# A change to a kernel

A Trainium2 kernel in Tile. Each change is traced through the code before it is run; then its result is given, and at the end why.

## The inputs

From the reference program:

~~~python
D_MODEL = 1024
BATCH = 1
SEQ = 1024
DEPTH = 1
CHUNK = 64
HEAD_DIM = 64
M_HEADS = 4
R_HEADS = 6
W_HEADS = 6
M_WIDTH = M_HEADS * HEAD_DIM
R_WIDTH = R_HEADS * HEAD_DIM
W_WIDTH = W_HEADS * HEAD_DIM
MIX_WIDTH = M_WIDTH + R_WIDTH + W_WIDTH
CONV_WIDTH = 4
W_LORA = 64
A_LORA = 64
G_LORA = 128
D_FF = -(-8 * D_MODEL // (3 * 256)) * 256
M_COLS = 4 * M_WIDTH + 2 * M_HEADS
R_COLS = 4 * R_WIDTH
W_COLS = 3 * W_WIDTH + W_LORA + A_LORA + G_LORA
P_COLS = M_COLS + R_COLS + W_COLS
RMS_EPS = 1e-6
HEAD_LN_EPS = 1e-5
RWKV_LN_EPS = 64e-5
ROPE_BASE = 10000.0
M_INIT = -1e30
kernel_name = "hybrid_mlstm_retention_rwkv7_trunk"
_first_inputs = setup_inputs
_narrow_inputs = setup_inputs
~~~

The reference program's inputs, by name, type and shape:

~~~text
x: float32 [1, 1024, 1024]
w_in: float32 [1, 1024, 3976]
ln1_g: float32 [1, 1024]
ln2_g: float32 [1, 1024]
lnf_g: float32 [1024]
m_conv: float32 [1, 4, 512]
m_b_i: float32 [1, 4]
m_b_f: float32 [1, 4]
m_ln_g: float32 [1, 256]
rw_mu: float32 [1, 1408]
rw_w0: float32 [1, 384]
rw_w_up: float32 [1, 64, 384]
rw_a0: float32 [1, 384]
rw_a_up: float32 [1, 64, 384]
rw_g_up: float32 [1, 128, 384]
rw_k_k: float32 [1, 384]
rw_k_a: float32 [1, 384]
rw_r_k: float32 [1, 384]
rw_ln_g: float32 [1, 384]
rw_ln_b: float32 [1, 384]
w_out: float32 [1, 1024, 1024]
w_gate: float32 [1, 1024, 2816]
w_up: float32 [1, 1024, 2816]
w_down: float32 [1, 2816, 1024]
~~~

## The kernel

This version passes the check below. Parts that the changes do not touch are left out, as marked.

~~~python
import math
from contextlib import ExitStack
import numpy as np
import concourse.bass as bass
import concourse.tile as tile
from concourse import mybir
from concourse._compat import with_exitstack
F32 = mybir.dt.float32
F32R = mybir.dt.float32r
AF = mybir.ActivationFunctionType
ALU = mybir.AluOpType
AX = mybir.AxisListType
PSUM = bass.MemoryType.PSUM
DRAM = bass.MemoryType.DRAM
P = 128
T = 1024
D = 1024
HF = 512
KT = 8
# ... lines 20 to 26 left out
VEC = {}
# ... lines 28 to 35 left out
CST = {}
# ... lines 37 to 45 left out
def trunk_kernel(ctx: ExitStack, tc: tile.TileContext, a: dict, out: bass.AP):
    nc = tc.nc
    V, S, G, PE, SY = nc.vector, nc.scalar, nc.gpsimd, nc.tensor, nc.sync
    const = ctx.enter_context(tc.tile_pool(name="const", bufs=1))
    act = ctx.enter_context(tc.tile_pool(name="act", bufs=4))
    dram = ctx.enter_context(tc.tile_pool(name="dram", bufs=1, space=DRAM))
    wp = ctx.enter_context(tc.tile_pool(name="wp", bufs=2))
    ev = ctx.enter_context(tc.tile_pool(name="ev", bufs=4))
    ps_a = ctx.enter_context(tc.tile_pool(name="ps_a", bufs=2, space=PSUM))
# ... lines 55 to 58 left out
        return ps_a.tile([P, HF], F32, name="acc", tag="acc")
    def misc_tile():
        return ps_m.tile([P, HF], F32, name="misc", tag="misc")
    def chain_tile():
        return ps_c.tile([P, HF], F32, name="chain", tag="chain")
# ... lines 64 to 66 left out
    SY.dma_start(out=vec, in_=a["vec"])
    def vc(name, i=0):
        lo = VEC[name][0] + i
        return vec[:, lo:lo + 1]
    def cc(name):
        lo, hi = CST[name]
        return cst[:, lo:hi]
    def split_hi(hi, src, scale=1.0):
        S.activation(hi, src, AF.Copy, scale=scale)
    def split_lo(lo, src, hi, eng=None):
        (eng or V).tensor_tensor(lo, src, hi.bitcast(F32), ALU.subtract)
    def w_raw(src):
        raw = wp.tile([P, KT, P], F32, name="wraw", tag="wraw")
# ... lines 80 to 98 stand in the diff
            PE.matmul(ps[:, t:t + 1], lhsT=acc[:, t * P:(t + 1) * P], rhs=ones1, start=True, stop=True)
        ms = pool.tile([P, KT], F32, name="ms", tag=f"ms{tag}")
        V.tensor_scalar(ms[:, :ntt], ps[:, :ntt], 1.0 / D, RMS_EPS, ALU.mult, ALU.add)
        G.tensor_tensor(dst[:, :ntt], ms[:, :ntt], neghalf[:, :ntt], ALU.pow)
    def rms_expand(ps, rstd, t0, n):
        for t in range(n):
            PE.matmul(ps[:, t * P:(t + 1) * P], lhsT=rstd[:, t0 + t:t0 + t + 1].broadcast_to([P, P]),
                      rhs=ident, start=True, stop=True)
    two = (0, 1)
    y_dram = [dram.tile([HF, D], F32, name=f"y_dram{h}", tag=f"y_dram{h}") for h in two]
    gate_dram = [dram.tile([KT, P, HF], F32, name=f"gate_dram{h}", tag=f"gate_dram{h}") for h in two]
    add_dram = [dram.tile([3, P, HF], F32, name=f"add_dram{h}", tag=f"add_dram{h}") for h in two]
    mqk_dram = [dram.tile([4, P, HF], F32, name=f"mqk_dram{h}", tag=f"mqk_dram{h}") for h in two]
    rqk_dram = [dram.tile([6, P, HF], F32, name=f"rqk_dram{h}", tag=f"rqk_dram{h}") for h in two]
    v_dram = [dram.tile([HF, 640], F32, name=f"v_dram{h}", tag=f"v_dram{h}") for h in two]
    GT = const.tile([P, 2, KT, 4], F32, name="GT")
    rstd = const.tile([P, KT], F32, name="rstd_x")
    rdec = const.tile([P, KT, 6], F32, name="rdec")
# ... lines 117 to 126 stand in the diff
            return t[:, 0:HF]
        n = int(np.prod(shape[1:]))
        v = t[:shape[0], 0:n]
        if len(shape) == 3:
# ... lines 131 to 137 stand in the diff
    sqa = [tmp(name="sqa") for _ in two]
    cst = const.tile([P, NCST], F32, name="cst")
    for h in range(2):
        sl = slice(h * HF, (h + 1) * HF)
        for k in range(KT):
            xt = etmp(name="xt")
            SY.dma_start(out=xt, in_=a["xT"][:, k, sl])
# ... lines 145 to 149 left out
            else:
                sq = tmp(name="sq")
# ... lines 152 to 171 left out
    up = sb.tile([P, 384], F32, name="up", tag="up")
    SY.dma_start(out=up, in_=a["wa_up"])
    for h in range(2):
        rms_stats(sb, sqa[h], 4, "a", rstd[:, 4 * h:4 * h + 4])
        ps = misc_tile()
        rms_expand(ps, rstd, 4 * h, 4)
# ... lines 178 to 194 stand in the diff
            else:
                G.tensor_copy(p[:, 0:1], carry)
            evict(ps, h, p[:, 1:HF + 1])
            if h == 0:
                G.tensor_copy(carry, p[:, HF:HF + 1])
# ... lines 200 to 211 stand in the diff
        PE.matmul(pa, lhsT=up[64:128, ch], rhs=wa[h][64:128, :], start=True, stop=True)
        th = tmp(name="th")
        S.activation(th, pa, AF.Tanh, scale=0.5, bias=ha0[:, i:i + 1])
        kk = tmp(name="kk")
        S.activation(kk, k, AF.Copy, scale=vc("k_k", i))
        t1 = tmp(name="t1")
        S.activation(t1, kk, AF.Square)
# ... lines 219 to 227 stand in the diff
        pb = misc_tile()
        PE.matmul(pb, lhsT=cc("bones"), rhs=t1, start=True, stop=True)
        V.tensor_tensor(t1, pb, v, ALU.mult)
        S.activation(t1, t1, AF.Identity, bias=vc("ln_b", i))
        SY.dma_start(out=add_dram[h][i], in_=t1)
        pw = misc_tile()
        PE.matmul(pw, lhsT=up[0:64, ch], rhs=wa[h][0:64, :], start=True, stop=True)
        cs = tmp(name="cs")
        S.activation(cs, pw, AF.Tanh, scale=0.5, bias=hw0[:, i:i + 1])
        V.tensor_scalar(cs, cs, 0.5, 0.5, ALU.mult, ALU.add)
        for z in (slice(0, 256), slice(256, 512)):
            V.tensor_tensor_scan(cs[:, z], data0=cc("reset"), data1=cs[:, z], initial=0.0, op0=ALU.mult, op1=ALU.add)
        er = tmp((P, 8, 65), "er")
        G.memset(er[:, :, 0:1], 1.0)
# ... lines 242 to 247 stand in the diff
                PE.matmul(pe[rows_of(q), t * P:(t + 1) * P],
                          lhsT=rn[:, 2 * t + q:2 * t + q + 1].broadcast_to([P, 64]), rhs=ident,
                          start=True, stop=True)
# ... lines 251 to 257 stand in the diff
            V.tensor_tensor(kb[rows, :, q, :], c3(th)[rows], c3(ek)[rows], ALU.mult)
# ... lines 259 to 264 stand in the diff
                pgm = misc_tile()
                g4 = pgm.rearrange("p (c x) -> p c x", c=4)
                for c in range(4):
                    PE.matmul(g4[:, c, :], lhsT=kb[rows, c0 + c, :, :].rearrange("p a t -> p (a t)"),
                              rhs=E[rows, c0 + c, q, 128:256], start=True, stop=True)
                cs4 = slice(c0, c0 + 4)
                msk = cc("mask_k").unsqueeze(1).broadcast_to([P, 4, 64])
                V.tensor_tensor(E[orow, cs4, q, 192:256], g4[rows, :, 0:64], msk[rows], ALU.mult)
                V.tensor_tensor(E[orow, cs4, q, 128:192], g4[orow, :, 0:64], msk[orow], ALU.mult)
                V.tensor_tensor(E[:, cs4, q, 64:128], g4[:, :, 64:128],
                                cc("mask_r").unsqueeze(1).broadcast_to([P, 4, 64]), ALU.mult)
# ... lines 276 to 281 stand in the diff
            for c in range(4):
                PE.transpose(out=pt[:, c * P:(c + 1) * P], in_=kb[:, c0 + c, :, :].rearrange("p a t -> p (a t)"),
                             identity=ident)
            S.copy(out=E[:, c0:c0 + 4, :, 0:64], in_=pt.rearrange("p (c q d) -> p c q d", c=4, q=2))
        X = sb.tile([P, 8, 2, 64], F32, name="X", tag="X", bufs=2)
        pt = misc_tile()
        for t in range(4):
            PE.transpose(out=pt[:, t * P:(t + 1) * P], in_=v[:, t * P:(t + 1) * P], identity=ident)
        p4 = pt.rearrange("p (t q d) -> p t q d", t=4, q=2)
        S.copy(out=X[64:128, 1::2, 0, :], in_=p4[64:128, :, 0, :])
# ... lines 292 to 350 stand in the diff
                if first:
                    st = sb.tile([P, 64], F32, name="st", tag="st", bufs=2)
                    G.memset(st, 0.0)
                    for q in range(2):
                        G.memset(X[rows_of(q), 0, q, :], 0.0)
                chn = chain_tile()
                pm = sb.tile([P, 64], F32, name="pm", tag="pm", bufs=2)
                for q in range(2):
                    PE.matmul(chn[rows_of(1 - q), 0:64], lhsT=E[:, c, q, 128:192], rhs=X[:, c, q, :],
                              start=True, stop=True)
                V.tensor_copy(pm, chn[:, 0:64])
                for q in range(2):
                    PE.matmul(chn[rows_of(q), 64:128], lhsT=E[rows_of(1 - q), c, q, 192:256], rhs=pm[rows_of(1 - q), :],
                              start=True, stop=True)
                S.copy(out=X[0:64, c, 0, :], in_=chn[0:64, 64:128])
                V.tensor_copy(X[64:128, c, 1, :], chn[64:128, 64:128])
                for q in range(2):
# ... lines 368 to 374 stand in the diff
                        V.scalar_tensor_tensor(nX[d, n, q, :], in0=st[d, :], scalar=dl[d, c:c + 1],
                                               in1=chn[d, 128:192], op0=ALU.mult, op1=ALU.add)
                        G.tensor_copy(nst[d, :], nX[d, n, q, :])
                for q in range(2):
                    d, o = rows_of(q), rows_of(1 - q)
                    PE.matmul(chn[o, 192:256], lhsT=E[:, c, q, 64:128], rhs=X[:, c, q, :], start=True, stop=False)
                    PE.matmul(chn[o, 192:256], lhsT=E[d, c, q, 192:256], rhs=st[d, :], start=False, stop=True)
# ... lines 382 to 400 stand in the diff
                pg = att_tile()
                PE.matmul(pg, lhsT=gup[:, i * P:(i + 1) * P], rhs=s, start=True, stop=True)
# ... lines 403 to 417 stand in the diff
                V.scalar_tensor_tensor(cv, in0=p[:, w:w + HF], scalar=vc("conv", 4 * j + w), in1=cv,
                                       op0=ALU.mult, op1=ALU.add)
            th = etmp(name="mth")
            S.activation(th, cv, AF.Tanh, scale=0.5)
# ... lines 422 to 436 stand in the diff
            los += [lo[:, k, :] for k in range(4)]
        for t in range(KT):
            ps = acc_tile()
            o = ps[:, 0:n]
            h, ts = t // 4, slice((t % 4) * P, (t % 4) * P + P)
            for k in range(KT):
                PE.matmul(o, lhsT=xh[h][:, k, ts], rhs=his[k], start=(k == 0), stop=False)
# ... lines 444 to 465 stand in the diff
            S.activation(th, x, AF.Tanh, scale=0.5)
            V.tensor_scalar(th, th, 0.5, 0.5, ALU.mult, ALU.add)
            if j < 2:
                V.tensor_scalar(th, th, vc("m_ln_g", j), None, ALU.mult)
# ... lines 470 to 475 stand in the diff
    def aw_tile(name):
        return at.tile([P, 768], F32, name=name, tag="aw", bufs=2)
    def av_tile(name):
        return at.tile([P, 384], F32, name=name, tag="av", bufs=2)
    def mlstm_gates():
# ... lines 481 to 488 left out
        V.scalar_tensor_tensor(t0, in0=gf, scalar=-1.0, in1=gf, op0=ALU.mult, op1=ALU.min)
        S.activation(t0, t0, AF.Exp)
        S.activation(t0, t0, AF.Ln, bias=1.0)
        V.scalar_tensor_tensor(t0, in0=gf, scalar=0.0, in1=t0, op0=ALU.min, op1=ALU.subtract)
        V.tensor_tensor_scan(gf, data0=ones, data1=t0, initial=0.0, op0=ALU.mult, op1=ALU.add)
        V.tensor_tensor(gg, gi, gf, ALU.subtract)
        V.tensor_tensor_scan(t1, data0=ones, data1=gg, initial=M_INIT, op0=ALU.mult, op1=ALU.max)
        bl_d = dram.tile([2, 32], F32, name="bl_d", tag="bl_d")
        SY.dma_start(out=bl_d[0].unsqueeze(1), in_=t1[:, P - 1:P])
        SY.dma_start(out=bl_d[1].unsqueeze(1), in_=gf[:, P - 1:P])
# ... lines 499 to 505 left out
        SY.dma_start(out=mp_d.rearrange("(c h) -> h c", h=4), in_=mp[:, 0:8])
        mpl = at.tile([32, 1], F32, name="mpl", tag="mpl")
        SY.dma_start(out=mpl, in_=mp_d.unsqueeze(1))
# ... lines 509 to 512 left out
        SY.dma_start(out=g_d, in_=t1)
        V.tensor_tensor(gf, gf, t1, ALU.add)
        S.activation(gf, gf, AF.Exp, scale=-1.0)
        S.activation(gi, t1, AF.Exp, scale=-1.0, bias=mpl)
        S.activation(t0, gg, AF.Exp, bias=ng)
        V.tensor_scalar(t0, t0, 0.125, None, ALU.mult)
        dec = at.tile([32, 1], F32, name="dec", tag="dec")
        S.activation(dec, mpl, AF.Exp, bias=ng)
        d_d = dram.tile([32], F32, name="d_d", tag="d_d")
        SY.dma_start(out=d_d.unsqueeze(1), in_=dec)
# ... lines 523 to 530 left out
        S.copy(out=tok, in_=pt[:, 0:P].rearrange("p (w c h) -> p w c h", w=4, c=8))
# ... lines 532 to 535 left out
    def mlstm_chunk(c):
        h2, sl = chunk_of(c)
        mq = aq_tile("mq")[:, 0:512].rearrange("p (k t) -> p k t", k=4)
        SY.dma_start(out=mq, in_=mqk_dram[h2][:, :, sl].rearrange("k p t -> p k t"))
        MV = av_tile("MV")[:, 0:260].rearrange("p (h d) -> p h d", h=4)
        G.memset(MV[:, :, 64:65], 1.0)
        SY.dma_start(out=MV[:, :, 0:64], in_=v_dram[h2][sl, 0:256].rearrange("p (h d) -> p h d", d=64))
        w = aw_tile("grep")[:, 0:512].rearrange("p (h t) -> p h t", h=4)
        SY.dma_start(out=w, in_=mg["g_d"][4 * c:4 * c + 4, :].unsqueeze(0).broadcast_to([P, 4, P]))
# ... lines 545 to 550 stand in the diff
            rows = rows_of(q)
            pss = att_tile()
# ... lines 553 to 564 left out
            if c:
                V.tensor_tensor(dst, p4[:, 1], mg["iw"][:, c, q::2].unsqueeze(2).broadcast_to([P, 2, 65]), ALU.mult)
                V.tensor_tensor(dst, dst, p4[:, 0], ALU.add)
# ... lines 568 to 570 left out
        V.scalar_tensor_tensor(dn, in0=hh[:, :, 64], scalar=-1.0, in1=hh[:, :, 64], op0=ALU.mult, op1=ALU.max)
        V.tensor_tensor(dn, dn, mg["emr"][:, c, :], ALU.max)
# ... lines 573 to 578 stand in the diff
        for p in range(2):
            PE.transpose(out=pk[:, p * P:(p + 1) * P], in_=mq[:, 2 + p, :], identity=ident)
        ks = at.tile([P, 384], F32, name="mks", tag="ak")[:, 0:256].rearrange("p (h d) -> p h d", d=64)
        V.tensor_tensor(ks, pk[:, 0:256].rearrange("p (h d) -> p h d", d=64),
                        mg["sw"][:, c, :].unsqueeze(2).broadcast_to([P, 4, 64]), ALU.mult)
        pc = att_tile()
        p3 = pc[:, 0:130].rearrange("p (a e) -> p a e", a=2)
        for p in range(2):
            for q in range(2):
                PE.matmul(p3[rows_of(q), p, :], lhsT=ks[:, 2 * p + q, :], rhs=MV[:, 2 * p + q, :], start=True, stop=True)
        nw = at.tile([P, 2, 65], F32, name="CS", tag="CS", bufs=2)
        if c == 0:
            S.copy(out=nw, in_=p3)
        else:
            for p in range(2):
# ... lines 594 to 599 stand in the diff
        rs = aw_tile("rs")[:, 0:768].rearrange("p (k t) -> p k t", k=6)
        rot = at.tile([P, 2, P], F32, name="rot", tag="rot")
        SY.dma_start(out=rot, in_=a["rot"][:, :, c * P:(c + 1) * P])
        src = rqk_dram[h2][:, :, sl].rearrange("k p t -> p k t")
        SY.dma_start(out=rq, in_=src)
        for b in range(4):
            SY.dma_start(out=rs[b * 32:(b + 1) * 32], in_=src[(b ^ 1) * 32:(b ^ 1) * 32 + 32])
        RV = av_tile("RV")
        SY.dma_start(out=RV, in_=v_dram[h2][sl, 256:640])
# ... lines 609 to 614 stand in the diff
            rows = rows_of(q)
            pss = att_tile()
            for p in range(3):
                PE.matmul(pss[:, p * P:(p + 1) * P], lhsT=rq[rows, 3 + p, :], rhs=rq[rows, p, :], start=True, stop=True)
            V.tensor_tensor(sw[:, q], pss[:, 0:384].rearrange("p (a j) -> p a j", a=3),
                            cc("tri").unsqueeze(1).broadcast_to([P, 3, P]), ALU.mult)
            po = att_tile()
            p3 = po[:, 0:192].rearrange("p (a e) -> p a e", a=3)
            for p in range(3):
                hd = 2 * p + q
                PE.matmul(p3[:, p, :], lhsT=sw[:, q, p, :], rhs=RV[:, hd * 64:hd * 64 + 64], start=True, stop=(c == 0))
                if c:
# ... lines 627 to 632 stand in the diff
        for p in range(3):
            PE.transpose(out=pk[:, p * P:(p + 1) * P], in_=rq[:, 3 + p, :], identity=ident)
        ks = at.tile([P, 384], F32, name="rks", tag="ak")
        S.copy(out=ks, in_=pk[:, 0:384])
        pr = att_tile()
        p3 = pr[:, 0:192].rearrange("p (a e) -> p a e", a=3)
        for p in range(3):
            for q in range(2):
                hd = slice((2 * p + q) * 64, (2 * p + q) * 64 + 64)
                PE.matmul(p3[rows_of(q), p, :], lhsT=ks[:, hd], rhs=RV[:, hd], start=True, stop=True)
        nw = at.tile([P, 3, 64], F32, name="RR", tag="RR", bufs=2)
        if c:
            V.tensor_tensor(nw, p3, RR["t"], ALU.add)
            G.tensor_tensor(nw, nw, cc("cdec").unsqueeze(2).broadcast_to([P, 3, 64]), ALU.mult)
# ... lines 647 to 652 stand in the diff
        SY.dma_start(out=add, in_=add_dram[h2][:, :, sl].rearrange("k p t -> p k t"))
        for j in range(2):
            y = tmp((P, 8, 64), "y")
            SY.dma_start(out=y, in_=y_dram[h2][sl, j * HF:(j + 1) * HF].rearrange("p (h d) -> p h d", d=64))
            gate = etmp(name="gate").rearrange("p (k t) -> p k t", k=4)
            SY.dma_start(out=gate, in_=gate_dram[h2][4 * j:4 * j + 4, :, sl].rearrange("k p t -> p k t"))
            mean = at.tile([P, 8], F32, name="mean", tag="mean", bufs=2)
            V.tensor_reduce(mean, y, AX.X, ALU.add)
            V.tensor_scalar(mean, mean, 1.0 / 64, None, ALU.mult)
            V.tensor_tensor(y, y, mean.unsqueeze(2).broadcast_to([P, 8, 64]), ALU.subtract)
            sq = tmp((P, 8, 64), "ysq")
            S.activation(sq, y, AF.Square)
            var = at.tile([P, 8], F32, name="var", tag="var", bufs=2)
            V.tensor_reduce(var, sq, AX.X, ALU.add)
            V.scalar_tensor_tensor(var, in0=var, scalar=1.0 / 64, in1=cc("eps")[:, 8 * j:8 * j + 8], op0=ALU.mult, op1=ALU.add)
            G.tensor_tensor(var, var, neghalf[:, 0:8], ALU.pow)
            V.tensor_tensor(y, y, var.unsqueeze(2).broadcast_to([P, 8, 64]), ALU.mult)
            pt = att_tile()
            for k in range(4):
                PE.transpose(out=pt[:, k * P:(k + 1) * P], in_=y[:, 2 * k:2 * k + 2, :].rearrange("p a d -> p (a d)"), identity=ident)
            p3 = pt.rearrange("p (k t) -> p k t", k=4)
            yt = tmp((P, 4, P), "yt")
            if j == 0:
                V.tensor_tensor(yt, p3, gate, ALU.mult)
            else:
                V.tensor_tensor(yt[:, 0, :], p3[:, 0], gate[:, 0, :], ALU.mult)
                for i in range(3):
                    V.scalar_tensor_tensor(yt[:, 1 + i, :], in0=p3[:, 1 + i], scalar=vc("ln_g", i), in1=add[:, i, :],
                                           op0=ALU.mult, op1=ALU.add)
                G.tensor_tensor(yt[:, 1:4, :], yt[:, 1:4, :], gate[:, 1:4, :], ALU.mult)
# ... lines 683 to 748 stand in the diff
        for f0 in range(0, FT, GRP):
            ah, al, dh, dl = [], [], [], []
            for f in range(f0, f0 + GRP):
                wg = load_w(a["w_gate"][f])
                wu = load_w(a["w_up"][f])
                a_h = sb.tile([P, 2, HF], F32R, name="a_h", tag="a_h", bufs=4)
                a_l = sb.tile([P, 2, HF], F32R, name="a_l", tag="a_l", bufs=4)
# ... lines 756 to 773 left out
            for h in range(2):
                for d in range(KT):
                    ps = chain_tile()
# ... lines 777 to 781 left out
        for h in range(2):
            sqa = sb.tile([P, HF], F32, name="sqa3", tag="sqa3", bufs=1)
            for k in range(KT):
                if k == 0:
                    S.activation(sqa, x2[h][:, k, :], AF.Square)
                else:
                    sq = etmp(name="sq3")
                    S.activation(sq, x2[h][:, k, :], AF.Square)
                    V.tensor_tensor(sqa, sqa, sq, ALU.add)
            rs = sb.tile([P, 4], F32, name="rsc", tag="rsc")
            rms_stats(sb, sqa, 4, "c", rs)
            pr = misc_tile()
# ... lines 794 to 798 left out
def _constants():
    f = np.float32
    c = np.zeros((P, NCST), f)
    def put(name, val):
        lo, hi = CST[name]
# ... lines 804 to 822 left out
    rot = np.stack([np.concatenate([cos] * 4), np.concatenate([-sin, sin, -sin, sin])], axis=1)
    return c, np.ascontiguousarray(rot, f)
def _layout(inp):
# ... lines 826 to 829 left out
    def tiles(cols):
        return w[:, cols].reshape(KT, P, -1).transpose(1, 0, 2)
    mo, ro, wo = 0, 1032, 2568
# ... lines 833 to 835 left out
    cm += [range(ro + i * P, ro + (i + 1) * P) for i in range(6)]
# ... lines 837 to 843 stand in the diff
    ar["w_out"] = np.ascontiguousarray(g["w_out"][0].reshape(KT, P, KT, P).transpose(2, 1, 0, 3))
    for n in ("w_gate", "w_up"):
        ar[n] = np.ascontiguousarray(g[n][0].reshape(KT, P, FT, P).transpose(2, 1, 0, 3))
    ar["w_down"] = np.ascontiguousarray(g["w_down"][0].reshape(FT, P, KT, P))
    vec = np.zeros((P, NVEC), np.float32)
    def put(name, val):
        lo, hi = VEC[name]
        vec[:, lo:hi] = val
    col = lambda v: v.reshape(-1, P).T
# ... lines 853 to 880 left out
~~~

## The check

Each version is built for the chip and then run in the instruction-level simulator with its race detector on. The run must end, and the outputs must be finite and agree with the reference within bounds. A version can fail by a data race, a semaphore race, a deadlock, NaN or inf, wrong values, a read of memory that it has not written, or a refusal by the build. The simulator fills memory that was never written with NaN and refuses most reads of bytes that still belong to an earlier tile. Tile gives a tile its slot at its first write; tiles of one tag take their slots in the order in which the code first writes them, while other ready work may be reordered; a deadlock over slots is found when the kernel is built.

## Change 1, to the kernel above

~~~diff
--- before.py
+++ after.py
@@ -80,19 +80,44 @@
         SY.dma_start(out=raw, in_=src)
         return raw
     def w_split(raw, eng=None):
-        hi = wp.tile([P, 1056], F32R, name="whi", tag="whi")[:, 0:1024].rearrange("p (k c) -> p k c", k=KT)
-        lo = wp.tile([P, 1056], F32R, name="wlo", tag="wlo")[:, 0:1024].rearrange("p (k c) -> p k c", k=KT)
+        hi = wp.tile([P, 1024], F32R, name="whi", tag="whi").rearrange("p (k c) -> p k c", k=KT)
+        lo = wp.tile([P, 1024], F32R, name="wlo", tag="wlo").rearrange("p (k c) -> p k c", k=KT)
         for ks in (slice(0, 4), slice(4, 8)):
             split_hi(hi[:, ks], raw[:, ks])
             split_lo(lo[:, ks], raw[:, ks], hi[:, ks], eng)
         return hi, lo
     def load_w(src, eng=None):
         return w_split(w_raw(src), eng)
-    def three(ps, hi, lo, xh, xl):
-        for k in range(KT):
+    def three(ps, hi, lo, xh, xl, ks=range(KT)):
+        for k in ks:
             PE.matmul(ps, lhsT=hi[:, k, :], rhs=xh[:, k, :], start=(k == 0), stop=False)
             PE.matmul(ps, lhsT=hi[:, k, :], rhs=xl[:, k, :], start=False, stop=False)
             PE.matmul(ps, lhsT=lo[:, k, :], rhs=xh[:, k, :], start=False, stop=(k == KT - 1))
+    clock, events = [0.0], {}
+    def signal(name, after=0.0):
+        events[name] = clock[0] + after
+    def weave(gens, sharing):
+        live = [[0.0, None, g] for g in gens + sharing]
+        holder = None
+        while live:
+            ready = [math.inf if (holder and s is not holder and s[2] in sharing) else
+                     max(s[0], events.get(s[1], math.inf)) if s[1] else s[0] for s in live]
+            clock[0] = max(clock[0], min(ready))
+            s = next(s for s, r in zip(live, ready) if r <= clock[0])
+            got = next(s[2], None)
+            if s is holder:
+                holder = None
+            if got is None:
+                live.remove(s)
+            elif isinstance(got, str):
+                s[0], s[1] = clock[0], got
+            else:
+                clock[0] += got[0]
+                s[0], s[1] = clock[0] + got[1], None
+                if len(got) == 3:
+                    holder = s
+    HALVES = (range(0, 2), range(2, 4), range(4, 6), range(6, 8))
+    PART = 6 * 0.214
     def rms_stats(pool, acc, ntt, tag, dst):
         ps = misc_tile()
         for t in range(ntt):
@@ -117,10 +142,12 @@
     RS = const.tile([P, T], F32, name="RS")
     def rows_of(q):
         return slice(q * 64, (q + 1) * 64)
+    big = ctx.enter_context(tc.tile_pool(name="big", bufs=2))
     ph1 = ctx.enter_context(ExitStack())
     sb = ph1.enter_context(tc.tile_pool(name="sb", bufs=1, reuse_waits="tile"))
     at = ph1.enter_context(tc.tile_pool(name="at", bufs=1, reuse_waits="tile"))
     NT = 10
+    CHAIN, INV, ATT, LN = 3.2, 0.35, 1.5, 2.0
     def tmp(shape=None, name="t"):
         t = sb.tile([P, 520], F32, name=name, tag="t", bufs=NT)
         if shape is None:
@@ -131,7 +158,7 @@
             v = v.rearrange("p (a b) -> p a b", b=shape[2])
         return v
     def etmp(n=HF, name="e"):
-        return ev.tile([P, 520], F32, name=name, tag="ev")[:, 0:n]
+        return ev.tile([P, 516], F32, name=name, tag="ev")[:, 0:n]
     xh = [act.tile([P, KT, HF], F32R, name="act", tag="act") for _ in two]
     xl = [act.tile([P, KT, HF], F32R, name="act", tag="act") for _ in two]
     raw0 = w_raw(a["w_cm"][0])
@@ -178,17 +205,21 @@
         S.copy(out=RS[:, h * HF:(h + 1) * HF], in_=ps)
     G.tensor_tensor(rdec, rstd.unsqueeze(2).broadcast_to([P, KT, 6]), cc("kdec").unsqueeze(1).broadcast_to([P, KT, 6]),
                     ALU.mult)
-    def proj(idx):
+    def proj(idx, done):
         hi, lo = first_w if idx == 0 else load_w(a["w_cm"][idx], G)
         for h in range(2):
             ps = acc_tile()
-            three(ps, hi, lo, xh[h], xl[h])
-            yield h, ps
+            for ks in HALVES:
+                three(ps, hi, lo, xh[h], xl[h], ks)
+                if ks.stop < KT:
+                    yield PART, 0.0, True
+            done(h, ps)
+            yield (PART, 0.0, True) if h == 0 else (PART, 0.0)
     def evict(ps, h, dst):
         V.tensor_tensor(dst, ps, RS[:, h * HF:(h + 1) * HF], ALU.mult)
-    def shift_mix(idx, alloc_p, alloc_m):
+    def shift_mix(idx, alloc_p, alloc_m, done):
         carry = sb.tile([P, 1], F32, name="carry", tag="carry", bufs=2)
-        for h, ps in proj(idx):
+        def mix(h, ps):
             p = alloc_p()
             if h == 0:
                 G.memset(p[:, 0:1], 0.0)
@@ -200,12 +231,33 @@
             m = alloc_m()
             S.activation(m, p[:, 1:HF + 1], AF.Copy, scale=omu[:, idx:idx + 1])
             V.scalar_tensor_tensor(m, in0=p[:, 0:HF], scalar=vc("mu", idx), in1=m, op0=ALU.mult, op1=ALU.add)
-            yield h, m
+            done(h, m)
+        yield from proj(idx, mix)
     wa = []
-    for h, m in shift_mix(0, lambda: tmp((P, HF + 1), "rp"), lambda: sb.tile([P, HF], F32, name="wa", tag="wa", bufs=2)):
+    def take_wa(h, m):
         S.activation(m[0:64, :], m[0:64, :], AF.Tanh)
         wa.append(m)
+    rkv = {}
+    def rwkv_proj():
+        yield from shift_mix(0, lambda: tmp((P, HF + 1), "rp"), lambda: sb.tile([P, HF], F32, name="wa", tag="wa", bufs=2), take_wa)
+        for i in range(3):
+            if i:
+                yield f"taken{i - 1}"
+            for n, j in (("r", 2), ("k", 5), ("v", 8)):
+                def take(h, m):
+                    rkv[n, i, h] = m
+                    if n == "v":
+                        signal(f"rkv{i}{h}", 1.5)
+                yield from shift_mix(j + i, lambda: tmp((P, HF + 1), "rp"), tmp, take)
     c3 = lambda z: z.rearrange("p (c t) -> p c t", t=64)
+    hv, hv_E = {}, {}
+    def rwkv_prep():
+        for i in range(3):
+            for h in range(2):
+                yield f"rkv{i}{h}"
+                if i:
+                    yield f"chain{i - 1}{h}"
+                yield from rwkv_half(i, h, *(rkv[n, i, h] for n in "rkv"))
     def rwkv_half(i, h, r, k, v):
         ch = slice(i * P, (i + 1) * P)
         pa = misc_tile()
@@ -219,9 +271,10 @@
         pn = misc_tile()
         for t in range(4):
             PE.matmul(pn[:, 2 * t:2 * t + 2], lhsT=t1[:, t * P:(t + 1) * P], rhs=cc("ind"), start=True, stop=True)
-        rn = sb.tile([P, 8], F32, name="rn", tag="rn", bufs=2)
+        rn = sb.tile([P, 8], F32, name="rn", tag="rn")
         V.tensor_scalar(rn, pn[:, 0:8], 1e-24, None, ALU.max)
         G.tensor_tensor(rn, rn, neghalf[:, 0:8], ALU.pow)
+        yield 0.8, 0.0
         S.activation(t1, th, AF.Identity, scale=hka[:, i:i + 1], bias=oka[:, i:i + 1])
         V.tensor_tensor(k, k, t1, ALU.mult)
         V.scalar_tensor_tensor(t1, in0=r, scalar=vc("r_k", i), in1=k, op0=ALU.mult, op1=ALU.mult)
@@ -242,6 +295,9 @@
         S.activation(er[:, :, 1:65], c3(cs), AF.Exp, scale=-EDEC)
         ek = cs
         S.activation(ek, cs, AF.Exp, scale=EDEC)
+        if h:
+            signal(f"taken{i}", 3.0)
+        yield 1.7, 4.0
         pe = misc_tile()
         for t in range(4):
             for q in range(2):
@@ -251,7 +307,7 @@
         V.tensor_tensor(kk, kk, pe, ALU.mult)
         V.tensor_scalar(th, th, -0.5, -0.5, ALU.mult, ALU.add)
         V.tensor_tensor(th, th, kk, ALU.mult)
-        E = sb.tile([P, 8, 2, 256], F32, name="E", tag="E", bufs=2)
+        E = big.tile([P, 8, 2, 256], F32, name="E", tag="E")
         kb = sb.tile([P, 8, 2, 64], F32, name="kb", tag="kb")
         for q in range(2):
             rows = rows_of(q)
@@ -259,6 +315,7 @@
             V.tensor_tensor(kb[rows, :, 1 - q, :], c3(k)[rows], c3(ek)[rows], ALU.mult)
             V.tensor_tensor(E[rows, :, q, 128:192], c3(kk)[rows], er[rows, :, 0:64], ALU.mult)
             V.tensor_tensor(E[rows, :, q, 192:256], c3(r)[rows], er[rows, :, 1:65], ALU.mult)
+        yield 0.9, 4.5
         for q in range(2):
             rows, orow = rows_of(q), rows_of(1 - q)
             for c0 in range(0, 8, 4):
@@ -276,6 +333,9 @@
         dl = sb.tile([P, 8], F32, name="dl", tag="dl", bufs=3)
         G.tensor_copy(dl, er[:, :, 64])
         inv = rwkv_inverse_issue(i, h, E)
+        hv_E[i, h] = E, inv
+        signal(f"ab{i}{h}", 3.0)
+        yield 3.6, 3.0
         V.tensor_tensor(kb, kb, er[:, :, 64:65].unsqueeze(3).broadcast_to([P, 8, 2, 64]), ALU.mult)
         for c0 in range(0, 8, 4):
             pt = misc_tile()
@@ -292,59 +352,76 @@
         S.copy(out=X[0:64, 0::2, 1, :], in_=p4[0:64, :, 1, :])
         V.tensor_copy(X[64:128, 0::2, 0, :], p4[0:64, :, 0, :])
         V.tensor_copy(X[0:64, 1::2, 1, :], p4[64:128, :, 1, :])
-        return dict(E=E, X=X, dl=dl, inv=inv)
+        hv[i, h] = dict(E=E, X=X, dl=dl)
+        signal(f"prep{i}{h}", 1.0)
+        yield 2.7, 1.0
     blk = lambda q, b: slice((1 - q) * 64 + b * 32, (1 - q) * 64 + b * 32 + 32)
     col = lambda b: slice(192 + b * 32, 224 + b * 32)
+    lane = lambda g: slice(32 * g, 32 * g + 32)
     def rwkv_inverse_issue(i, h, E):
         ab_d = dram.tile([2, 2, 8, 32, 32], F32, name="ab_d", tag=f"ab_d{i}{h}")
         for q in range(2):
             for b in range(2):
                 SY.dma_start(out=ab_d[b, q].rearrange("c s t -> s c t"), in_=E[blk(q, b), :, q, col(b)])
-        MN = sb.tile([64, 32, 32], F32, name="MN", tag="MN", bufs=1)
-        R = sb.tile([64, 16, 32], F32, name="R", tag="inv", bufs=2)
-        for g in range(2):
-            SY.dma_start(out=MN[32 * g:32 * g + 32], in_=ab_d.rearrange("b q c s t -> (b q c) s t"))
-        return MN, R
-    def rwkv_inverse(i, h, E, inv):
-        MN, R = inv
-        rt = sb.tile([64, 128], F32, name="rtmp", tag="rtmp")
-        for g in range(2):
-            G.tensor_copy(R[32 * g:32 * g + 32], MN[32 * g:32 * g + 32, g::2, :])
-        for u in range(1, 31):
-            n, w = (u + 1) // 2, 31 - u
-            tv = rt[:, 0:n * w].rearrange("p (s t) -> p s t", t=w)
-            V.tensor_tensor(tv, R[:, 0:n, u:u + 1].broadcast_to([64, n, w]),
-                            MN[:, u:u + 1, u + 1:32].broadcast_to([64, n, w]), ALU.mult)
-            V.tensor_tensor(R[:, 0:n, u + 1:32], R[:, 0:n, u + 1:32], tv, ALU.add)
-        r_d = dram.tile([2, 2, 8, 32, 32], F32, name="r_d", tag=f"r_d{i}{h}")
-        rf = R.rearrange("p s t -> p (s t)")
-        for g in range(2):
-            G.memset(rf[32 * g:32 * g + 32, g::34], 1.0)
-            SY.dma_start(out=r_d.rearrange("b q c (j g) t -> g (b q c) j t", g=2)[g], in_=R[32 * g:32 * g + 32])
-        tq = sb.tile([P, HF], F32, name="tq", tag="inv", bufs=2)
-        T11, Q = (tq[:, z:z + 256].rearrange("p (c t) -> p c t", c=8) for z in (0, 256))
-        pq, pr = misc_tile(), misc_tile()
-        q3, r3 = (z.rearrange("p (c t) -> p c t", c=16) for z in (pq, pr))
-        for q in range(2):
-            for b in range(2):
-                SY.dma_start(out=E[blk(q, b), :, q, col(b)], in_=r_d[b, q].rearrange("c s t -> s c t"))
-            V.transpose(out=T11[blk(q, 0)], in_=E[blk(q, 0), :, q, col(0)])
-        for c in range(8):
-            for q in range(2):
-                PE.matmul(q3[blk(q, 1), c, :], lhsT=E[blk(q, 0), c, q, col(1)], rhs=T11[blk(q, 0), c, :],
-                          start=True, stop=True)
-        for q in range(2):
-            S.copy(out=Q[blk(q, 1)], in_=q3[blk(q, 1), 0:8])
-        for c in range(8):
-            for q in range(2):
-                PE.matmul(r3[blk(q, 0), c, :], lhsT=Q[blk(q, 1), c, :], rhs=E[blk(q, 1), c, q, col(1)],
-                          start=True, stop=True)
-        for q in range(2):
-            S.copy(out=E[blk(q, 0), :, q, col(1)], in_=r3[blk(q, 0), 0:8])
-    def rwkv_chain(i, hv):
+        return ab_d
+    def rwkv_inverse():
+        for i in range(3):
+            for h in range(2):
+                yield f"ab{i}{h}"
+                E, ab_d = hv_E[i, h]
+                MN = sb.tile([P, 32, 32], F32, name="MN", tag="MN")
+                R = sb.tile([P, 8, 32], F32, name="R", tag="R")
+                rt = sb.tile([P, 72], F32, name="rtmp", tag="rtmp")
+                for g in range(4):
+                    SY.dma_start(out=MN[lane(g)], in_=ab_d.rearrange("b q c s t -> (b q c) s t"))
+                for g in range(4):
+                    G.tensor_copy(R[lane(g)], MN[lane(g), g::4, :])
+                yield 0.0, 4.0
+                for u in range(1, 31):
+                    n, w = (u + 3) // 4, 31 - u
+                    tv = rt[:, 0:n * w].rearrange("p (s t) -> p s t", t=w)
+                    V.tensor_tensor(tv, R[:, 0:n, u:u + 1].broadcast_to([P, n, w]),
+                                    MN[:, u:u + 1, u + 1:32].broadcast_to([P, n, w]), ALU.mult)
+                    V.tensor_tensor(R[:, 0:n, u + 1:32], R[:, 0:n, u + 1:32], tv, ALU.add)
+                    yield 0.0, INV
+                r_d = dram.tile([2, 2, 8, 32, 32], F32, name="r_d", tag=f"r_d{i}{h}")
+                rf = R.rearrange("p s t -> p (s t)")
+                for g in range(4):
+                    G.memset(rf[lane(g), g::36], 1.0)
+                    SY.dma_start(out=r_d.rearrange("b q c (j g) t -> g (b q c) j t", g=4)[g], in_=R[lane(g)])
+                tq = sb.tile([P, HF], F32, name="tq", tag="inv", bufs=2)
+                T11, Q = (tq[:, z:z + 256].rearrange("p (c t) -> p c t", c=8) for z in (0, 256))
+                for q in range(2):
+                    for b in range(2):
+                        SY.dma_start(out=E[blk(q, b), :, q, col(b)], in_=r_d[b, q].rearrange("c s t -> s c t"))
+                yield 0.0, 7.0
+                for q in range(2):
+                    V.transpose(out=T11[blk(q, 0)], in_=E[blk(q, 0), :, q, col(0)])
+                pqr = misc_tile()
+                q3, r3 = (pqr[:, z:z + 256].rearrange("p (c t) -> p c t", c=8) for z in (0, 256))
+                for c in range(8):
+                    for q in range(2):
+                        PE.matmul(q3[blk(q, 1), c, :], lhsT=E[blk(q, 0), c, q, col(1)], rhs=T11[blk(q, 0), c, :],
+                                  start=True, stop=True)
+                for q in range(2):
+                    S.copy(out=Q[blk(q, 1)], in_=q3[blk(q, 1)])
+                for c in range(8):
+                    for q in range(2):
+                        PE.matmul(r3[blk(q, 0), c, :], lhsT=Q[blk(q, 1), c, :], rhs=E[blk(q, 1), c, q, col(1)],
+                                  start=True, stop=True)
+                for q in range(2):
+                    S.copy(out=E[blk(q, 0), :, q, col(1)], in_=r3[blk(q, 0)])
+                signal(f"inv{i}{h}", 2.5)
+                yield 2.0, 1.0
+    def rwkv_chain():
+        for i in range(3):
+            yield from rwkv_chain_pair(i)
+    def rwkv_chain_pair(i):
         st = None
         for h in range(2):
-            E, X, dl = (hv[h][n] for n in ("E", "X", "dl"))
+            yield f"inv{i}{h}"
+            yield f"prep{i}1"
+            E, X, dl = (hv[i, h][n] for n in ("E", "X", "dl"))
             yw = sb.tile([P, 8, 64], F32, name="yw", tag="inv", bufs=2)
             for c in range(8):
                 first, last = h == 0 and c == 0, h == 1 and c == 7
@@ -368,7 +445,7 @@
                     if not last:
                         PE.matmul(chn[rows_of(q), 128:192], lhsT=E[:, c, q, 0:64], rhs=X[:, c, q, :], start=True, stop=True)
                 if not last:
-                    nX, n = (X, c + 1) if c < 7 else (hv[1]["X"], 0)
+                    nX, n = (X, c + 1) if c < 7 else (hv[i, 1]["X"], 0)
                     nst = sb.tile([P, 64], F32, name="st", tag="st", bufs=2)
                     for q in range(2):
                         d = rows_of(q)
@@ -382,19 +459,15 @@
                 S.copy(out=yw[:, c, :], in_=chn[:, 192:256])
                 if not last:
                     st = nst
+                yield 0.7, CHAIN
+            signal(f"chain{i}{h}", 1.0)
             for q in range(2):
                 cl = 640 + (2 * i + q) * 64
                 SY.dma_start(out=y_dram[h][:, cl:cl + 64].rearrange("(c t) d -> t c d", t=64), in_=yw[rows_of(1 - q)])
-    def rwkv_pair(i):
-        rkv = [[m for _, m in shift_mix(j + i, lambda: tmp((P, HF + 1), "rp"), tmp)] for j in (2, 5, 8)]
-        hv = [rwkv_half(i, h, *(z[h] for z in rkv)) for h in range(2)]
-        for h in range(2):
-            rwkv_inverse(i, h, hv[h]["E"], hv[h]["inv"])
-        rwkv_chain(i, hv)
     def rwkv_gate():
         gup = at.tile([P, 384], F32, name="gup", tag="ak")
         SY.dma_start(out=gup, in_=a["g_up"])
-        for h, s in shift_mix(1, lambda: etmp(HF + 1, "gp"), lambda: etmp(name="sgl")):
+        def take(h, s):
             S.activation(s, s, AF.Tanh, scale=0.5)
             V.tensor_scalar(s, s, 0.5, 0.5, ALU.mult, ALU.add)
             for i in range(3):
@@ -403,15 +476,19 @@
                 g = etmp(name="g")
                 S.copy(out=g, in_=pg)
                 SY.dma_start(out=gate_dram[h][5 + i], in_=g)
+        yield from shift_mix(1, lambda: etmp(HF + 1, "gp"), lambda: etmp(name="sgl"), take)
+        yield 5.0, 0.0
     def mlstm_proj(j):
-        prev = None
-        for h, ps in proj(11 + j):
+        carry = sb.tile([P, 3], F32, name="carry3", tag="carry3", bufs=2)
+        def conv(h, ps):
             p = etmp(HF + 3, "mp")
             if h == 0:
                 G.memset(p[:, 0:3], 0.0)
             else:
-                G.tensor_copy(p[:, 0:3], prev[:, HF:HF + 3])
+                G.tensor_copy(p[:, 0:3], carry)
             evict(ps, h, p[:, 3:HF + 3])
+            if h == 0:
+                G.tensor_copy(carry, p[:, HF:HF + 3])
             cv = etmp(name="cv")
             S.activation(cv, p[:, 3:HF + 3], AF.Copy, scale=vc("conv", 4 * j + 3))
             for w in range(3):
@@ -422,15 +499,15 @@
             V.tensor_scalar(th, th, 0.5, 0.5, ALU.mult, ALU.add)
             V.tensor_tensor(th, th, cv, ALU.mult)
             SY.dma_start(out=mqk_dram[h][j], in_=th)
-            prev = p
+        yield from proj(11 + j, conv)
     def v_proj(g):
-        n, c0 = ((264, 0), (256, 264), (128, 520))[g]
+        n, c0 = (256, 256, 136)[g], 256 * g
         his, los = [], []
         for k0 in (0, 4):
             raw = wp.tile([P, 4, n], F32, name="vraw", tag="wraw")
             SY.dma_start(out=raw, in_=a["w_tm"][:, k0:k0 + 4, c0:c0 + n])
-            hi = wp.tile([P, 1056], F32R, name="vhi", tag="whi")[:, 0:4 * n].rearrange("p (k c) -> p k c", k=4)
-            lo = wp.tile([P, 1056], F32R, name="vlo", tag="wlo")[:, 0:4 * n].rearrange("p (k c) -> p k c", k=4)
+            hi = wp.tile([P, 1024], F32R, name="vhi", tag="whi")[:, 0:4 * n].rearrange("p (k c) -> p k c", k=4)
+            lo = wp.tile([P, 1024], F32R, name="vlo", tag="wlo")[:, 0:4 * n].rearrange("p (k c) -> p k c", k=4)
             split_hi(hi, raw)
             split_lo(lo, raw, hi, G)
             his += [hi[:, k, :] for k in range(4)]
@@ -444,22 +521,25 @@
                 PE.matmul(o, lhsT=xh[h][:, k, ts], rhs=los[k], start=False, stop=False)
                 PE.matmul(o, lhsT=xl[h][:, k, ts], rhs=his[k], start=False, stop=(k == KT - 1))
             vt = etmp(n, "vt")
+            m = n // 64 * 64
             if g == 0:
                 S.activation(vt, o, AF.Copy, scale=rstd[:, t:t + 1])
-                G.tensor_copy(GT[:, :, t, :], vt[:, 256:264].rearrange("p (w h) -> p w h", h=4))
-                SY.dma_start(out=v_dram[h][ts, 0:256], in_=vt[:, 0:256])
             else:
                 nh, h0 = n // 64, 4 * (g - 1)
-                V.tensor_tensor(vt.rearrange("p (h d) -> p h d", d=64), o.rearrange("p (h d) -> p h d", d=64),
+                V.tensor_tensor(vt[:, 0:m].rearrange("p (h d) -> p h d", d=64), o[:, 0:m].rearrange("p (h d) -> p h d", d=64),
                                 rdec[:, t, h0:h0 + nh].unsqueeze(2).broadcast_to([P, nh, 64]), ALU.mult)
-                SY.dma_start(out=v_dram[h][ts, 256 * g:256 * g + n], in_=vt)
+            if g == 2:
+                S.activation(GT[:, :, t, :], o[:, 128:136].rearrange("p (w h) -> p w h", h=4), AF.Copy, scale=rstd[:, t:t + 1])
+            SY.dma_start(out=v_dram[h][ts, 256 * g:256 * g + m], in_=vt[:, 0:m])
+            yield (24 * 0.42e-3 * n, 0.0, True) if t < KT - 1 else (24 * 0.42e-3 * n, 0.0)
     def ret_proj(j):
-        for h, ps in proj(15 + j):
+        def take(h, ps):
             x = etmp(name="rx")
             evict(ps, h, x)
             SY.dma_start(out=rqk_dram[h][j], in_=x)
+        yield from proj(15 + j, take)
     def gate_proj(j):
-        for h, ps in proj(21 + j):
+        def take(h, ps):
             x = etmp(name="gx")
             evict(ps, h, x)
             th = etmp(name="gth")
@@ -470,6 +550,7 @@
             else:
                 V.tensor_tensor(th, th, x, ALU.mult)
             SY.dma_start(out=gate_dram[h][j], in_=th)
+        yield from proj(21 + j, take)
     mg = {}
     def aq_tile(name):
         return at.tile([P, 768], F32, name=name, tag="aq", bufs=2)
@@ -545,6 +626,7 @@
         G.tensor_tensor(w, w, cc("causal").unsqueeze(1).broadcast_to([P, 4, P]), ALU.add)
         for h in range(4):
             S.activation(w[:, h, :], w[:, h, :], AF.Exp, scale=-1.0, bias=mg["gs"][:, c, h:h + 1])
+        yield 0.0, 4.0
         hh = at.tile([P, 384], F32, name="hh", tag="ay")[:, 0:260].rearrange("p (h d) -> p h d", h=4)
         y = hh[:, :, 0:64]
         for q in range(2):
@@ -573,6 +655,7 @@
         V.reciprocal(dn, dn)
         V.tensor_tensor(y, y, dn.unsqueeze(2).broadcast_to([P, 4, 64]), ALU.mult)
         SY.dma_start(out=y_dram[h2][sl, 0:256].rearrange("p (h d) -> p h d", d=64), in_=y)
+        yield 2.0, 0.0
         if c == KT - 1:
             return
         pk = att_tile()
@@ -594,6 +677,7 @@
                 V.scalar_tensor_tensor(nw[:, p, :], in0=CS["t"][:, p, :], scalar=mg["decr"][:, c, p:p + 1],
                                        in1=p3[:, p, :], op0=ALU.mult, op1=ALU.add)
         CS["t"] = nw
+        yield 0.8, ATT
     def ret_chunk(c):
         h2, sl = chunk_of(c)
         rq = aq_tile("rq")[:, 0:768].rearrange("p (k t) -> p k t", k=6)
@@ -609,6 +693,7 @@
         G.tensor_tensor(rs, rs, rot[:, 1:2, :].broadcast_to([P, 6, P]), ALU.mult)
         V.tensor_tensor(rq, rq, rot[:, 0:1, :].broadcast_to([P, 6, P]), ALU.mult)
         V.tensor_tensor(rq, rq, rs, ALU.add)
+        yield 0.0, 5.0
         sw = aw_tile("rsw")[:, 0:768].rearrange("p (q a t) -> p q a t", q=2, a=3)
         y = at.tile([P, 6, 64], F32, name="ry", tag="ay")
         for q in range(2):
@@ -627,6 +712,7 @@
                     PE.matmul(p3[:, p, :], lhsT=rq[rows, p, :], rhs=RR["t"][rows, p, :], start=False, stop=True)
             V.tensor_tensor(y[:, q::2, :], p3, cc("qdec")[:, q::2].unsqueeze(2).broadcast_to([P, 3, 64]), ALU.mult)
         SY.dma_start(out=y_dram[h2][sl, 256:640], in_=y.rearrange("p h d -> p (h d)"))
+        yield 3.3, 0.0
         if c == KT - 1:
             return
         pk = att_tile()
@@ -647,6 +733,7 @@
         else:
             V.tensor_tensor(nw, p3, cc("cdec").unsqueeze(2).broadcast_to([P, 3, 64]), ALU.mult)
         RR["t"] = nw
+        yield 1.1, ATT
     def head_norms(t, yh, yl):
         h2, sl = chunk_of(t)
         add = av_tile("add").rearrange("p (k t) -> p k t", k=3)
@@ -683,66 +770,77 @@
             ks = slice(4 * j, 4 * j + 4)
             split_hi(yh[:, ks, sl], yt)
             split_lo(yl[:, ks, sl], yt, yh[:, ks, sl])
-    rwkv_pair(0)
-    v_proj(0)
-    mlstm_proj(0)
-    rwkv_pair(1)
-    mlstm_proj(1)
-    mlstm_proj(2)
-    mlstm_proj(3)
-    rwkv_pair(2)
-    rwkv_gate()
-    mlstm_gates()
-    for t in range(KT):
-        mlstm_chunk(t)
-    v_proj(1)
-    v_proj(2)
-    for j in (0, 3, 1, 4, 2, 5):
-        ret_proj(j)
-    for t in range(KT):
-        ret_chunk(t)
-    for j in range(5):
-        gate_proj(j)
-    yT = []
-    for h in range(2):
-        yT.append([act.tile([P, KT, HF], F32R, name="act", tag="act") for _ in two])
-        for t in range(4):
-            head_norms(4 * h + t, *yT[h])
-    ph1.close()
-    h2h, h2l = [], []
-    x2p = ctx.enter_context(tc.tile_pool(name="x2p", bufs=1, reuse_waits="tile"))
-    x2 = [x2p.tile([P, KT, HF], F32, name=f"x2_{h}", tag=f"x2_{h}") for h in range(2)]
-    with ExitStack() as ph2b:
-        sb = ph2b.enter_context(tc.tile_pool(name="sb2b", bufs=1, reuse_waits="tile"))
+            yield 0.9, LN
+    yT, x2, h2h, h2l = [], [], [], []
+    def norms():
         for h in range(2):
+            yield f"chain2{h}"
+            for n in ("mlstm", "ret"):
+                yield f"{n}{h}"
+            yield "projected"
+            yT.append([act.tile([P, KT, HF], F32R, name="act", tag="act") for _ in two])
+            for t in range(4):
+                yield from head_norms(4 * h + t, *yT[h])
+            signal(f"normed{h}", 2.0)
+    def out_proj():
+        for h in range(2):
+            yield f"normed{h}"
             yh, yl = yT[h]
-            SY.dma_start(out=x2[h], in_=a["xT"][:, :, h * HF:(h + 1) * HF])
+            x = big.tile([P, KT, HF], F32, name=f"x2_{h}", tag="E")
+            x2.append(x)
+            SY.dma_start(out=x, in_=a["xT"][:, :, h * HF:(h + 1) * HF])
+            sqa = tmp(name="sqa2")
             for d in range(KT):
                 hi, lo = load_w(a["w_out"][d])
                 ps = acc_tile()
-                three(ps, hi, lo, yh, yl)
-                V.tensor_tensor(x2[h][:, d, :], x2[h][:, d, :], ps, ALU.add)
-            sqa = sb.tile([P, HF], F32, name="sqa2", tag="sqa2")
-            for k in range(KT):
-                if k == 0:
-                    S.activation(sqa, x2[h][:, k, :], AF.Square)
+                for ks in HALVES:
+                    three(ps, hi, lo, yh, yl, ks)
+                    yield (PART, 0.0, True) if ks.stop < KT else (PART, 0.0)
+                V.tensor_tensor(x[:, d, :], x[:, d, :], ps, ALU.add)
+                if d == 0:
+                    S.activation(sqa, x[:, d, :], AF.Square)
                 else:
-                    sq = sb.tile([P, HF], F32, name="sq2", tag="sq2", bufs=2)
-                    S.activation(sq, x2[h][:, k, :], AF.Square)
-                    V.tensor_tensor(sqa, sqa, sq, ALU.add)
-            rs = sb.tile([P, 4], F32, name="rsb", tag="rsb")
+                    sq = tmp(name="sq2")
+                    S.activation(sq, x[:, d, :], AF.Square)
+                    G.tensor_tensor(sqa, sqa, sq, ALU.add)
+            rs = sb.tile([P, 4], F32, name="rsb", tag="rsb", bufs=2)
             rms_stats(sb, sqa, 4, "b", rs)
             pr = misc_tile()
             rms_expand(pr, rs, 0, 4)
             hh_ = act.tile([P, KT, HF], F32R, name="act", tag="act")
             hl_ = act.tile([P, KT, HF], F32R, name="act", tag="act")
-            for k in range(KT):
-                t = sb.tile([P, HF], F32, name="h2t", tag="sq2", bufs=2)
-                V.scalar_tensor_tensor(t, in0=x2[h][:, k, :], scalar=vc("ln2_g", k), in1=pr, op0=ALU.mult, op1=ALU.mult)
-                split_hi(hh_[:, k, :], t)
-                split_lo(hl_[:, k, :], t, hh_[:, k, :])
             h2h.append(hh_)
             h2l.append(hl_)
+            for k in range(KT):
+                z = tmp(name="h2t")
+                V.scalar_tensor_tensor(z, in0=x[:, k, :], scalar=vc("ln2_g", k), in1=pr, op0=ALU.mult, op1=ALU.mult)
+                split_hi(hh_[:, k, :], z)
+                split_lo(hl_[:, k, :], z, hh_[:, k, :])
+    def fillers():
+        yield from rwkv_gate()
+        yield from v_proj(0)
+        yield from v_proj(2)
+        for j in range(4):
+            yield from mlstm_proj(j)
+        mlstm_gates()
+        signal("qkv_m", 12.0)
+        yield from v_proj(1)
+        for j in (0, 3, 1, 4, 2, 5):
+            yield from ret_proj(j)
+        signal("qkv_r", 5.0)
+        for j in range(5):
+            yield from gate_proj(j)
+        signal("projected", 5.0)
+    def attention():
+        for name, start, chunk in (("mlstm", "qkv_m", mlstm_chunk), ("ret", "qkv_r", ret_chunk)):
+            yield start
+            for t in range(KT):
+                yield from chunk(t)
+                if t % 4 == 3:
+                    signal(f"{name}{t // 4}", 3.0)
+    weave([rwkv_chain(), rwkv_inverse(), rwkv_prep(), norms(), attention()],
+          [rwkv_proj(), out_proj(), fillers()])
+    ph1.close()
     with ExitStack() as ph3:
         sb = ph3.enter_context(tc.tile_pool(name="sb3", bufs=2, reuse_waits="tile"))
         GRP = 2
@@ -837,7 +935,7 @@
     cm += [range(mo + 768 + i * P, mo + 768 + (i + 1) * P) for i in range(2)]
     cm += [range(ro + 1152 + i * P, ro + 1152 + (i + 1) * P) for i in range(3)]
     ar["w_cm"] = np.ascontiguousarray(np.stack([tiles(np.array(c)) for c in cm]))
-    tm = np.concatenate([np.arange(512, 768), np.arange(1024, 1032), np.arange(ro + 768, ro + 1152)])
+    tm = np.concatenate([np.arange(512, 768), np.arange(ro + 768, ro + 1152), np.arange(1024, 1032)])
     ar["w_tm"] = np.ascontiguousarray(tiles(tm))
     ar["wa_up"] = np.ascontiguousarray(np.concatenate([g["rw_w_up"][0], g["rw_a_up"][0]], axis=0))
     ar["g_up"] = np.ascontiguousarray(g["rw_g_up"][0])
~~~

### Trace

1. The hunks, in order.
- `w_split`: `whi`/`wlo` become 1024 wide.
- `three` gains `ks`; `signal`, `weave`, `HALVES` and `PART` are new.
- Pool `big` (bufs=2) opens before `ph1`; `etmp` is 516 wide.
- `proj`, `shift_mix` take a `done` callback and now yield times.
- `rwkv_proj`, `rwkv_prep` are new; `rwkv_half` yields; `rn` has one slot; `E` moves to `big`.
- The inverse uses 128 partitions, tags `MN`, `R`, `rtmp`, and one misc bank `pqr`.
- The chain waits on events; tag `inv` now holds `tq` and `yw` only.
- `mlstm_proj` uses `carry3`; `v_proj` regroups columns, with `GT` filled in group 2; `w_tm` is reordered.
- Attention and norms yield; `out_proj` puts x2 in tag `E` and its scratch in tag `t`.
- The straight call list becomes `weave`.

2. `w_split`, `etmp`. Eight 128-column blocks are 1024. The `etmp` widths are at most HF+3 = 515 ≤ 516, and `tmp` keeps 520 = 8*65. These fit.

3. `three` in parts: `start=(k == 0)` occurs only in range(0,2), `stop` only at k = 7 in range(6,8). Can a foreign matmul clear the bits mid-group? The PSUM page says `first_mm` clears one bank's written quadrants; other generators write other tiles in other banks, while `ps` holds its own. Closed.

4. `weave`. A three-element yield sets `holder`, which makes the other `sharing` generators infinite. `proj` yields three elements at every part except the last of h=1, so both halves finish before another weight user starts. With `whi`/`wlo` bufs=2, `v_proj` takes two of each and keeps the holder over t = 0..6, releasing at t = 7. `out_proj` releases after its last part but before the `V.tensor_tensor(x[:, d, :]...)`; by then `fillers` has signalled "projected" and has no later yields, and `rwkv_proj` has ended. Closed.

5. Can the events form a cycle? `rwkv_proj` i waits `taken{i-1}`, raised in half (i-1,1). That half waits `chain{i-2}1`. Chain (i,0) waits `inv{i}0` and `prep{i}1`; half (i,1) waits `chain{i-1}1`. Inverse waits `ab`, raised by prep. Norms wait chain, attention, "projected"; `out_proj` waits norms. No arrow goes forward in i, and within one i they run from projection to prep to inverse to chain. A holder never yields a string. No cycle.

6. Callback closures: `take` reads `n, i` during the `yield from` of its own iteration. `rkv{i}{h}` is raised at "v", after both halves of r and k. `first_w` is used by idx 0, the first weight use of the weave. `sb` is rebound only after `weave` returns.

7. Inverse, four lanes. `R[lane(g)]` holds rows s = 4j+g. At u=1, n=1: rows 0..3 take part, including s=2,3 below the diagonal. Is R[s,u] zero there? The block comes through `mask_k`, whose values are left out; the old code at odd u already took s=u and relied on zero on the diagonal. The recurrence is unit-triangular, with the diagonal set to 1 only later, so the block must be triangular; a masked product gives zero below and adds nothing. At u=13: n=4, w=18, 72 elements, exactly `rtmp`'s 72. u=9: 66; u=17: 70; u=21: 60. At u=30: n=8, w=1. Diagonal `g::36`: 36j+g is row j, column 4j+g; the last is 252+3 = 255 < 256. `r_d` with (j g), g=4, restores s. All four lanes of `MN` are filled by DMA before `G.tensor_copy`. Lanes start at 0/32/64/96. Legal.

8. `pqr`: `q3` is columns 0:256, `r3` is 256:512, 8*32 each: one 2 KiB bank. For q=0, q3 lands in partitions 96..127, r3 in 64..95; for q=1, 32..63 and 0..31. Does PE writing r3 meet ScalarE still reading q3 of the other q? The quadrants differ, which the PSUM page measures as clean, and Tile serializes engine pairs on one bank of a tile. Two row tiles in flight also go to different quadrants. No group accumulates. Reads cover only written quadrants.

9. Tag `t`, 10 slots. Could i=0 overrun? After v of h=0 at time T, the clock goes to T+1.284, then 2.568; `rkv00` (T+1.5) is ready, half (0,0) runs its first segment (3.368) and second (5.068), and sleeps until 9.068. At 7.636 `done(1)` allocates `rp` and m for v. Live in code order: r0, k0, v0, r1, k1, th, kk, cs, er = 9, plus `rp` = 10, plus v1 = 11. So v1 must wait. Does a release depend on it? The next segment of half (0,0) uses `pe`, `E` and `kb`, allocates no tag-`t` tile and reads neither `rp` nor v1; it ends th, kk, k0, r0. That work is ready and may be reordered ahead, so a slot frees. No cycle.

10. Tag `t` later. For i≥1, if all six r/k/v are live: 6 + th, kk, cs, er = 10, exact (t1's last read is emitted before cs). In half (i,1), at `taken{i}`: r1, k1, v1, th, kk, cs, er = 7; the next projection needs at least 5.1 us per half, while the half drops th, kk, k, r after about 5.7. Any excess over ten again waits on work that takes no `t` slot. In `out_proj`: sqa2 and one or two scratch, with y, ysq, yt from norms: under ten.

11. Tag `E`: order E00, E01, ..., E21, x2_0, x2_1. E(i,h) follows `chain{i-1}{h}`; x2_0 follows `normed0`, hence `chain20`, so E20's last read is already issued; likewise x2_1. `big` opened before `ph1`, so x2 outlives `ph1.close()`.

12. Tag `act`, 4 slots: xh/xl end at "projected"; yT0 and yT1 take slots; hh0/hl0 follow the last read of yT0 in `out_proj(0)`. If hh0 precedes yT1, live is yT0's successor set plus two, still four. No cycle.

13. Tag `inv`: one `tq` plus one `yw` at a time, two slots. `rn` with one slot: prep is sequential. `X`, two slots: X(i,h) follows `chain{i-1}{h}`; at chain (i,0) c=7, `hv[i, 1]["X"]` exists because of `prep{i}1`. `ak`: `gup` is last read before `qkv_m`, so attention comes after. `av`: one RV/MV and one `add`, two slots.

14. `v_proj`: widths 256, 256, 136 at c0 = 0, 256, 512; total 648. New `tm`: 256 mLSTM values, 384 retention values, 8 gates at 640..647, i.e. o[:,128:136]. m = 256, 256, 128; nh = 4, then 2 from h0 = 4: six `rdec` heads. `GT` is written by ScalarE from PSUM (legal) in group 2, before `mlstm_gates()`. Stores cover 0..639 of `v_dram`.

15. DRAM reads: `signal(chain...)` precedes the `y_dram` stores, but no yield separates them, so norms are emitted after. `gate_dram` is covered by "projected", `add_dram` by the halves, `mqk`/`rqk` by `qkv_m`/`qkv_r`. Correct order for Tile's dependencies.

16. Space: E and x2 keep 32 KiB. `R` adds 1024 B, `carry3`, `rsb`, `msb` some tens; `whi`/`wlo`/`wraw` at 128 B * 6 give back 768, `rtmp` 224, `rn` 32. Growth is about a hundred bytes; the constant total is left out.

17. Weighing: no fault followed. The riskiest access is v1's write as eleventh `t` tile, closed by the segment with `E = big.tile(...)`, which frees th and kk without needing v1. Remaining doubt is the slot scheduler and the unseen space total. The forecast is a pass.

Verdict before the run: it passes the check (chance of passing: 80 in 100).

### Result

The version passed the check.

## Why change 1 passed

A near version deadlocked:

~~~text
DeadlockException: Deadlock detected!
Tile RV_5348 (needed by I-5349, InstDMACopy from kernel.py::692) is waiting for a slot of tag 'av' of pool 'at' (bufs=2); all of that tag's slots are held by RV_4914, RV_5127.
Tile rks_5043 (needed by I-5044, InstTensorCopy from kernel.py::722) is waiting for a slot of tag 'ak' of pool 'at' (bufs=1); all of that tag's slots are held by gup_4809.
Tile whi_5667 (needed by I-5669, InstActivation from kernel.py::75) is waiting for a slot of tag 'whi' (without tag= or offset=, a tile's tag is its name) of pool 'wp' (bufs=2); all of that tag's slots are held by whi_5295, whi_5504.
[cut]
~~~

From that version to this one:

~~~diff
--- before.py
+++ after.py
@@ -818,4 +818,5 @@
                 split_lo(hl_[:, k, :], z, hh_[:, k, :])
     def fillers():
+        yield from rwkv_gate()
         yield from v_proj(0)
         yield from v_proj(2)
@@ -828,5 +829,4 @@
             yield from ret_proj(j)
         signal("qkv_r", 5.0)
-        yield from rwkv_gate()
         for j in range(5):
             yield from gate_proj(j)
~~~

The place most easily broken is tag `ak` of pool `at`, which the message gives `bufs=1`. `gup` takes that slot, and so do `mks` and `rks` in the attention chunks. `weave` interleaves `fillers` with `attention`, so the position of `rwkv_gate` decides whether these uses overlap.

Here `yield from rwkv_gate()` opens `fillers`. All six `pg` matmuls that read `gup` (two halves, three `i`) are emitted before `fillers` continues, and so before `signal("qkv_m", 12.0)`, on which `attention` waits. No `ak` tile of a chunk can come between the write of `gup` and its last read.

The near version ran `rwkv_gate` after `signal("qkv_r", 5.0)`. The `gup` load was then emitted next to the retention chunks, with its reads still to come. The message has `rks_5043` waiting for the slot held by `gup_4809`, `RV_5348` waiting behind `RV_4914` and `RV_5127`, and `whi_5667` waiting for two held weight tiles. The message is cut, so the link that keeps `gup` from its last read is not printed; likely it runs through work queued behind these waits. The rule comes from the message and the code: a slot is free only after its holder's last use.

The trace in hindsight. The forecast was right. Step 13 decides it: "`gup` is last read before `qkv_m`". Step 17 instead ranks tag `t` riskiest; no run shows a failure there.

Step 13's "`av`: one RV/MV and one `add`" holds only as a count of tiles live in code order: nothing limits attention to one slot, and the near run shows two RV tiles, `RV_4914` and `RV_5127`, holding both.

Step 8 leaves out the PSUM page's vendor warning that different row tiles may not access one bank at the same time. Collisions between row tiles were measured within one quadrant; this case is not run on a chip.

Steps 7 and 16 rested on left-out mask values and space totals. The pass settles both for the simulator and build, and the slot order in steps 9 to 13.

To carry over. When straight-line phases become interleaved generators, list every tile that shares a one-slot tag across generators, and check that an event or emission order puts the first holder's last read before the next tile's first write.
